# A change to a kernel

A Trainium2 kernel in Tile for eight cores. Each change is traced through the code before it is run; then its result is given, and at the end why.

## The inputs

From the reference program:

~~~python
D_MODEL = 1024
BATCH = 1
SEQ = 256
DEPTH = 2
DEC_BATCH = 1
DEC_SEQ = 512
PAST_LEN = 128
N_MEM = 256
HY_WIDTH = 512
HY_CONV = 3
HY_EMB = 33
HY_BANDS = (HY_EMB - 1) // 2
HY_ORDER = 64
HY_DECAY_TARGET = 1e-2
HY_FAST_PCT = 0.3
HY_SLOW_PCT = 1.5
SSM_WIDTH = 512
SSM_HEAD_DIM = 64
SSM_HEADS = SSM_WIDTH // SSM_HEAD_DIM
SSM_GROUPS = 2
SSM_STATE = 128
SSM_CONV = 5
SSM_CHUNK = 128
BC_WIDTH = SSM_GROUPS * SSM_STATE
XBC_WIDTH = SSM_WIDTH + 2 * BC_WIDTH
MIX_WIDTH = HY_WIDTH + SSM_WIDTH
IN_WIDTH = 3 * HY_WIDTH + SSM_WIDTH + XBC_WIDTH + 2 * SSM_HEADS
XA_HEADS = 4
XA_HEAD_DIM = D_MODEL // XA_HEADS
D_FF = 4 * D_MODEL
EPS = 1e-5
kernel_name = "hyena_ssd_parallel_encoder"
f32 = jnp.float32
~~~

The reference program's inputs, by name, type and shape, before any split over the cores:

~~~text
x_prompt: bfloat16 [1, 256, 1024]
x_sample: bfloat16 [1, 512, 1024]
mem_prompt: bfloat16 [1, 256, 1024]
mem_sample: bfloat16 [1, 256, 1024]
norm_mix: bfloat16 [2, 1024]
w_in: bfloat16 [2, 1024, 3088]
hy_conv_w: bfloat16 [2, 3, 1536]
hy_conv_b: bfloat16 [2, 1536]
hy_fw1: bfloat16 [2, 33, 64]
hy_fb1: bfloat16 [2, 64]
hy_fw2: bfloat16 [2, 64, 64]
hy_fb2: bfloat16 [2, 64]
hy_fw3: bfloat16 [2, 64, 1024]
hy_fb3: bfloat16 [2, 1024]
hy_sin_freq: bfloat16 [2, 64]
hy_bias: bfloat16 [2, 512]
hy_norm: bfloat16 [2, 512]
ssm_conv_w: bfloat16 [2, 5, 1024]
ssm_conv_b: bfloat16 [2, 1024]
ssm_dt_bias: bfloat16 [2, 2, 8]
ssm_A_log: bfloat16 [2, 2, 8]
ssm_D: bfloat16 [2, 8]
ssm_norm: bfloat16 [2, 512]
w_out: bfloat16 [2, 1024, 1024]
norm_xattn: bfloat16 [2, 1024]
norm_mem: bfloat16 [2, 1024]
w_q: bfloat16 [2, 1024, 1024]
w_kv: bfloat16 [2, 1024, 2048]
w_o: bfloat16 [2, 1024, 1024]
norm_mlp: bfloat16 [2, 1024]
w_up: bfloat16 [2, 1024, 4096]
w_down: bfloat16 [2, 4096, 1024]
norm_final: bfloat16 [1024]
~~~

## The kernel

This version passes the check below. Parts that the changes do not touch are left out, as marked.

~~~python
import math
import numpy as np
import concourse.bass as bass
import concourse.tile as tile
from concourse import mybir
BF = mybir.dt.bfloat16
HF = mybir.dt.float16
FR = mybir.dt.float32r
F32 = mybir.dt.float32
ALU = mybir.AluOpType
AF = mybir.ActivationFunctionType
AX = mybir.AxisListType
# ... lines 13 to 25 left out
def _tables():
# ... lines 27 to 32 left out
    for L in (512, 256):
# ... lines 34 to 40 left out
        db = d.copy()
        db[0] = 0.0
        dec.append(np.stack([d, db], axis=1)[order])
        ks = np.concatenate([np.arange(0, L, 2), np.arange(1, L, 2)])
        ang = math.pi * (ks[:, None] + 0.5) * (np.arange(H)[None, :] + 0.5) / L
        for m in (np.cos(ang) + np.sin(ang), np.cos(ang) - np.sin(ang)):
            fwd.append(m.T.reshape(H // 128, 128, L).transpose(1, 0, 2).reshape(128, -1))
            inv.append(m.reshape(L // 128, 128, H).transpose(1, 0, 2).reshape(128, -1))
        wk = (ks + 0.5) * math.pi / L / 2
        tp.append(((np.cos(wk) + np.sin(wk)) / (4 * L)).reshape(-1, 128).T)
        tm.append(((np.cos(wk) - np.sin(wk)) / (4 * L)).reshape(-1, 128).T)
    feats = np.concatenate(feats, axis=1).astype(np.float32)
    hi = _bf16(feats)
    t["feats"] = np.concatenate([hi, _bf16(feats - hi)], axis=0)
# ... lines 55 to 58 left out
    for r in range(8):
        rows = []
        for d in dec:
            L = d.shape[0]
            rows.append(d[:, :, 64 * r:64 * r + 64].reshape(L // 128, 128, 128).transpose(1, 0, 2).reshape(128, -1))
# ... lines 64 to 82 left out
def kernel(tc, ins, outs):
# ... lines 84 to 90 left out
    pools = [tc.sbuf_pool(name="const", bufs=1), tc.sbuf_pool(name="w16", bufs=4), tc.sbuf_pool(name="wl", bufs=1),
             tc.sbuf_pool(name="work", bufs=1), tc.sbuf_pool(name="rot", bufs=2), tc.psum_pool(name="ps", bufs=8)]
    entered = [p.__enter__() for p in pools]
    ET = mybir.EngineType
    try:
        with tc.manual_schedule(engines={ET.PE, ET.Activation, ET.DVE, ET.SP}):
            _body(tc, nc, ins, outs, D, *entered)
    finally:
        for p in reversed(pools):
            p.__exit__(None, None, None)
def _body(tc, nc, ins, outs, D, cp, wp16, wl, wk, rt, pp):
    V, S, G, PE = nc.vector, nc.scalar, nc.gpsimd, nc.tensor
    SY = nc.sync
    pid = SY.partition_id()
    OFF = dict(P=0, W=9344, Wd=14976, BCe=21120, BCm=27264, vv=28032, xT=31104, E=33408,
               zz=16512, xs=34176, x0=37248, gs=40320, Bt=43392, Ct=44928, zrh=46464, zrl=47232, xsr=48000, xs16=48768,
               ma=50304, mb=52352, Y=52352, yt=54400, yt2=22144, Y2=24192, rb=55680, kvk=56448, kvv=58496, wkvh=0, wkvl=4096,
               ybuf=14976, yr=18048, ysq=9344, yw=10880, ynh=13952, ynl=15488, xsq=21120, xwf=22656, xwh=25728, xwl=27264,
               qTs=31104, qTp=34176, Pm=37248, PT=39296, oT=40832,
               hT=9344, sb=15488, rv=21632, rl=27776, on=30848, scr=45696,
               wdt_t=9344, wdt_f=10368, sc_t=10624, crow=14464, feats=11520, junk=17536, junk2=18048, zf=28032, dtr=53376, rbm=6144, wdt_g=10368, ma2=26240, mb2=28288, wdt16=11008, rdg=21120)
    def ar(shape, dt, name, bufs=1):
        return wk.tile(shape, dt, name=name, tag="ar_" + name, offset=OFF[name], bufs=bufs)
    def dbg(name, ap):
        if DBG is not None:
            DBG(nc, name, ap)
    def ps(dt=F32):
        return pp.tile([128, 512 if dt == F32 else 1024], dt, name="ps", tag="ps")
# ... lines 119 to 132 left out
    def bc(ap, shape):
        return ap.to_broadcast(shape)
    fw1 = cp.tile([66, 2, 64], BF, name="fw1")
    for a in range(2):
        S.dma_start(out=fw1[33 * a:33 * a + 33], in_=ins["hy_fw1"].rearrange("l e o -> e l o"))
    fcol = cp.tile([128, 3], BF, name="fcol")
    for i, n in enumerate(("hy_fb1", "hy_fb2", "hy_sin_freq")):
        S.dma_start(out=fcol[:, i:i + 1], in_=ins[n].rearrange("l o -> (l o)").unsqueeze(1))
    tab(SILU)
    feats = ar([66, 768], BF, "feats")
    G.dma_start(out=feats[:], in_=D["feats"][:, :])
    fw2 = cp.tile([128, 128], BF, name="fw2")
    V.memset(fw2[:], 0.0)
    for l in range(2):
        G.dma_start(out=fw2[64 * l:64 * l + 64, 64 * l:64 * l + 64], in_=ins["hy_fw2"][l])
    xrow = [wp16.tile([128, 4, 1024], BF, name="w8", tag="w8") for _ in range(2)]
    memr = wp16.tile([128, 4, 1024], BF, name="w8", tag="w8")
    xsv = ins["x_sample"][0].rearrange("(j p) f -> p j f", p=128)
    xpv = ins["x_prompt"][0].rearrange("(j p) f -> p j f", p=128)
    cst = cp.tile([128, 6, 128], BF, name="cst")
    SY.dma_start(out=cst[:], in_=D["cst"].rearrange("p (a b) -> p a b", a=6))
    ident, negf, negb, halfm, meanm, ones = (cst[:, i, :] for i in range(6))
    for j in range(4):
        SY.dma_start(out=xrow[0][:, j], in_=xsv[:, j])
    prow = cp.tile([96, 128], BF, name="prow")
# ... lines 158 to 166 stand in the diff
        return i
    WCOL = ((256, 2048 + 512), (320, 1024), (128, 2048), (192, 512), (0, 1536), (64, 0))
    def load_win(l, cols=range(6), w=None):
        w = w or wl.tile([128, 8, 384], BF, name="win")
        src = ins["w_in"][l].rearrange("(k p) f -> p k f", p=128)
        for i in cols:
            col, base = WCOL[i]
            wdma(w[:, :, col:col + 64], src[:, :, bass.ds(off + base, 64)])
        return w
    def load_wkv(l):
        w = wl.tile([128, 8, 2, 128], BF, name="wkv")
        src = ins["w_kv"][l].rearrange("(k p) (a f) -> p k a f", p=128, a=2)
        for a in range(2):
            wdma(w[:, :, a, :], src[:, :, a, bass.ds(pid * 128, 128)])
        return w
    def load_sq(name, l):
        w = [wp16.tile([128, 4, 1024], BF, name="w8", tag="w8") for _ in range(2)]
        if name == "w_out":
            s0 = ins["w_out"][l, 512:1024, :].rearrange("(r p) f -> p r f", p=64)
            s1 = ins["w_out"][l, 0:512, :].rearrange("(r p) f -> p r f", p=64)
            for q in range(2):
                wdma(w[q][0:64], s0[:, 4 * q:4 * q + 4])
                wdma(w[q][64:128], s1[:, 4 * q:4 * q + 4])
        else:
            src = ins[name][l].rearrange("(k p) f -> p k f", p=128)
            for q in range(4):
                wdma(w[q // 2][:, 2 * (q % 2):2 * (q % 2) + 2], src[:, 2 * q:2 * q + 2])
        return w
    def load_mlp(l):
        wm = wl.tile([128, 8192], BF, name="WM", tag="WM")
        u = wm[:, 0:4096].rearrange("p (k f) -> p k f", k=8)
        src = ins["w_up"][l].rearrange("(k p) f -> p k f", p=128)
        for q in range(2):
            wdma(u[:, 4 * q:4 * q + 4], src[:, 4 * q:4 * q + 4])
        d = wm[:, 4096:8192].rearrange("p (k f) -> p k f", k=4)
        src = ins["w_down"][l].rearrange("(k p) f -> p k f", p=128)
        for q in range(2):
            wdma(d[:, 2 * q:2 * q + 2], src[:, 2 * q:2 * q + 2])
        return u, d
    win = load_win(0, (0, 1))
# ... lines 207 to 209 left out
    SY.dma_start(out=fw3[:], in_=ins["hy_fw3"].rearrange("l o (d c) -> (l o) d c", d=2)[:, :, bass.ds(off, 64)])
    brow = cp.tile([1, 4, 64], BF, name="brow")
    SY.dma_start(out=brow[:], in_=ins["hy_fb3"].rearrange("l (d c) -> (l d) c", d=2)[:, bass.ds(off, 64)].unsqueeze(0))
    hbrow = cp.tile([1, 2, 64], BF, name="hbrow")
    SY.dma_start(out=hbrow[:], in_=ins["hy_bias"][:, bass.ds(off, 64)].unsqueeze(0))
    wdt16 = ar([128, 2, 8, 2], BF, "wdt16")
    for l in range(2):
        for d in range(2):
            SY.dma_start(out=wdt16[:, l, :, d:d + 1], in_=ins["w_in"][l].rearrange("(k p) f -> p k f", p=128)[:, :, bass.ds(pid + (3072 + 8 * d), 1)])
    srow = cp.tile([1, 10], BF, name="srow")
    for i, n in enumerate(("ssm_dt_bias", "ssm_A_log")):
        SY.dma_start(out=srow[:, 4 * i:4 * i + 4], in_=ins[n].rearrange("l d h -> (l d) h")[:, bass.ds(pid, 1)].rearrange("a o -> o a"))
    SY.dma_start(out=srow[:, 8:10], in_=ins["ssm_D"][:, bass.ds(pid, 1)].rearrange("a o -> o a"))
    load_win(0, (2, 3), win)
    crow = ar([12, 3, 128], BF, "crow")
    V.memset(crow[:], 0.0)
    cw = ins["hy_conv_w"].rearrange("l t (g c) -> (l t) g c", g=3)
# ... lines 227 to 235 left out
    G.dma_start(out=trif[:], in_=D["trif"].rearrange("p (a b) -> p a b", a=3))
# ... lines 237 to 258 left out
    wkv = load_wkv(0)
    for i, n in enumerate(("mem_sample", "mem_prompt")):
        wdma(memr[:, 2 * i:2 * i + 2], ins[n][0].rearrange("(j p) f -> p j f", p=128))
# ... lines 262 to 267 left out
    identh = cp.tile([128, 128], HF, name="identh")
# ... lines 269 to 275 left out
    def mk_winr(eng, g):
        eng.tensor_tensor(winr[:, :, g * 128:(g + 1) * 128], win[:, :, g * 128:(g + 1) * 128], bc(nmix[0].unsqueeze(2), [128, 8, 128]), ALU.mult)
    xT = ar([128, 8, 768], FR, "xT")
    rss = cp.tile([128, 10], F32, name="rss")
    junk = ar([128, 1024], BF, "junk")
    rb = ar([128, 768], F32, "rb")
    rbm = ar([128, 512], F32, "rbm")
    def x_in(J, eng):
        src = xrow[J // 4][:, J % 4]
        p_ = ps(BF)
        for k in range(8):
            PE.transpose(p_[:, k * 128:(k + 1) * 128], src[:, k * 128:(k + 1) * 128], ident)
        eng(xT[:, :, J * 128:(J + 1) * 128], p_[:].rearrange("p (k r) -> p k r", k=8))
    def x_sq(J):
        S.activation(junk[:], xrow[J // 4][:, J % 4], AF.Square, accum_out=rss[:, J:J + 1])
    def rowbc(cols, dst):
        n = len(cols)
        p = ps()
        for i, J in enumerate(cols):
            rdg = ar([128, 128], F32, "rdg", bufs=6)
            V.tensor_scalar(rdg[:], identf[:], rss[:, J:J + 1], None, ALU.mult)
            PE.matmul(p[:, i * 128:(i + 1) * 128], onesf, rdg[:], start=True, stop=True)
        S.copy(dst, p[:, 0:n * 128])
    nxa = [prm[:, 16 + 8 * l:24 + 8 * l] for l in range(2)]
    nmem = [prm[:, 32 + 8 * l:40 + 8 * l] for l in range(2)]
    nmlp = [prm[:, 48 + 8 * l:56 + 8 * l] for l in range(2)]
    nfin = prm[:, 64:72]
    nout = [prm[:, 72 + 8 * l:80 + 8 * l] for l in range(2)]
    scl = cp.tile([128, 10], F32, name="scl")
    negA = cp.tile([128, 4], F32, name="negA")
    wdt = cp.tile([128, 2, 8, 4], HF, name="wdt")
# ... lines 307 to 309 left out
    def params_to_columns():
        p_ = ps(BF)
# ... lines 312 to 314 left out
        V.tensor_copy(cbias[0:64].rearrange("p l g -> p g l"), cprm[0:64, :, 10:12])
        V.tensor_copy(cbias[64:128].rearrange("p l g -> p g l"), cprm[64:128, :, 6:8])
    def gains_to_columns():
        p_ = ps(BF)
        PE.transpose(p_[:, 0:88], prow[0:88, :], ident[0:88, 0:88])
        V.tensor_copy(prm[:, 16:88], p_[:, 16:88])
    def scalars_to_columns():
# ... lines 322 to 329 stand in the diff
        V.tensor_copy(wdt[:, :, :, 0:2], wdtf[:])
        V.tensor_tensor(wdt[:, :, :, 2:4], wdtf[:], wdt[:, :, :, 0:2], ALU.subtract)
    def stat(sq, n, mat, out):
        p = ps()
        for k in range(8):
            PE.matmul(p[:, 0:n], mat, sq[:, k], start=(k == 0), stop=(k == 7))
        S.activation(out, p[:, 0:n], AF.Ln, bias=epsT[:, 0:1])
        S.activation(out, out, AF.Exp, scale=-0.5)
    def normed(h, gain):
        sq = rt.tile([128, 8, 48], BF, name="sqh")
        S.activation(sq[:], x[:, :, h, :], AF.Square)
        xw = rt.tile([128, 8, 48], F32, name="xwh", bufs=1)
        V.tensor_tensor(xw[:], x[:, :, h, :], bc(gain.unsqueeze(2), [128, 8, 48]), ALU.mult)
        r = rt.tile([128, 48], F32, name="rh")
        stat(sq, 48, meanm, r[:])
        u = rt.tile([128, 8, 48], HF, name="uh")
# ... lines 346 to 352 stand in the diff
    def make_diag(l, eng):
        lo, hi = slice(0, 64), slice(64, 128)
        for g in (2, 1, 0):
            n = (10, 5, 0)[g]
            if g:
                eng.tensor_tensor(dg[lo, n:n + 5, lo], bc(ident[lo, lo].unsqueeze(1), [64, 5, 64]), bc(cprm[lo, g, 5 * l:5 * l + 5].unsqueeze(2), [64, 5, 64]), ALU.mult)
                n += 1
            eng.tensor_tensor(dg[hi, n:n + 3, hi], bc(ident[hi, hi].unsqueeze(1), [64, 3, 64]), bc(cprm[hi, g, 3 * l:3 * l + 3].unsqueeze(2), [64, 3, 64]), ALU.mult)
# ... lines 361 to 373 left out
    def filter_net(get):
        V.tensor_scalar(frs[:], fcol[:, 2:3], 1.0 / (2 * math.pi), None, ALU.mult)
        V.tensor_tensor(fbs[:], fcol[:, 0:2], bc(frs[:], [128, 2]), ALU.mult)
        G.tensor_copy(fw2f[:], fw2[:])
# ... lines 378 to 380 left out
        def lin(st):
            for o0, w in ((0, 512), (512, 256)):
                p_ = ps()
                sl = slice(o0, o0 + w)
# ... lines 385 to 388 left out
                if st:
                    S.activation(y[:, sl], p_[:, 0:w], AF.Identity, bias=fbs[:, st:st + 1], scale=frs[:, 0:1])
                else:
                    V.tensor_scalar(y[:, sl], p_[:, 0:w], frs[:, 0:1], fbs[:, st:st + 1], ALU.mult, ALU.add)
                eng = V if st else G
                eng.tensor_scalar(k[:, sl], y[:, sl], MAGIC, MAGIC, ALU.add, ALU.subtract)
                eng.tensor_tensor(y[:, sl], y[:, sl], k[:, sl], ALU.subtract)
        def sin(st):
            for o0, w in ((0, 512), (512, 256)):
                sl = slice(o0, o0 + w)
                S.activation((h2 if st else h1)[:, sl], y[:, sl], AF.Sin, scale=2 * 3.1415925)
        return lin, sin
    def spectra(l, get):
        hp = l == 0
# ... lines 403 to 405 left out
        pmf = d6(get(768, F32)) if hp else None
        pmh = d6(get(768, HF))
        pml = d6(get(768, HF)) if hp else None
        ta, tb, td, te = (base[:, 256 * i:256 * i + 256].rearrange("p (f c) -> p f c", f=4) for i in range(4))
        def part_a():
            f3 = fw3f[64 * l:64 * l + 64]
            for t0, nt in ((0, 4), (4, 2)):
                p = ps()
                PE.matmul(p[:, 0:nt * 128], ones[0:1, :], bc(brow[:, 2 * l:2 * l + 2, :].rearrange("p d c -> p (d c)").unsqueeze(1), [1, nt, 128]), start=True, stop=False)
# ... lines 415 to 418 left out
        def taps(eng):
            dst = pmf if hp else pmh
            eng.tensor_tensor(pms[:, :, 0, :], hd[:, :, 0, :], hd[:, :, 1, :], ALU.add)
            eng.tensor_tensor(pms[:, :, 1, :], hd[:, :, 0, :], hd[:, :, 1, :], ALU.subtract)
            for a, b, h in ((0, 0, 2), (4, 4, 1)):
                for o, op in ((0, ALU.add), (h, ALU.subtract)):
                    eng.tensor_tensor(dst[:, a + o:a + o + h], pms[:, a:a + h], pms[:, a + h:a + 2 * h], op)
            if hp:
                S.copy(pmh, pmf)
                eng.tensor_tensor(pml, pmf, pmh, ALU.subtract)
        KR = wl.tile([128, 6, 64], F32, name="KR")
        KS = wl.tile([128, 6, 64], F32, name="KS")
        def part_b(which):
            for m, t0, nt in ((fws, 0, 4), (fwp, 4, 2))[which:which + 1]:
                hh = nt // 2
                pa, pb = ps(), ps()
                for a, pt in ((0, pa), (1, pb)):
                    for f in range(nt):
                        o = t0 + hh * ((f >= hh) ^ a)
                        terms = [(0, pmh, t) for t in range(hh)]
                        if hp:
                            terms += [(0, pml, t) for t in range(hh)] + [(1, pmh, t) for t in range(hh)]
                        for i, (c, v, t) in enumerate(terms):
# ... lines 442 to 444 left out
                tp = bc(theta[:, t0:t0 + nt].unsqueeze(2), [128, nt, 64])
                tm = bc(theta[:, 6 + t0:6 + t0 + nt].unsqueeze(2), [128, nt, 64])
# ... lines 447 to 450 left out
                V.tensor_tensor(KR[:, t0:t0 + nt], ta[:, 0:nt], tb[:, 0:nt], ALU.add)
                V.tensor_tensor(KS[:, t0:t0 + nt], td[:, 0:nt], te[:, 0:nt], ALU.subtract)
            return KR, KS
        return part_a, taps, part_b
    memT = cp.tile([128, 8, 512], BF, name="memT")
    def mem_prep():
        junk2 = ar([128, 1024], BF, "junk2")
        for J in range(4):
            S.activation(junk2[:], memr[:, J], AF.Square, accum_out=rss[:, 6 + J:7 + J])
        G.tensor_scalar(rss[:, 6:10], rss[:, 6:10], 1.0 / 1024, EPS, ALU.mult, ALU.add)
        G.tensor_tensor(rss[:, 6:10], rss[:, 6:10], mhalf[:, 0:4], ALU.pow)
        yield
        for J in range(4):
            p_ = ps(BF)
            for k in range(8):
                PE.transpose(p_[:, k * 128:(k + 1) * 128], memr[:, J, k * 128:(k + 1) * 128], ident)
            S.copy(memT[:, :, J * 128:(J + 1) * 128], p_[:].rearrange("p (k r) -> p k r", k=8))
        rowbc(range(6, 10), rbm[:])
# ... lines 469 to 496 stand in the diff
        def send():
            xchg(K, kk[:], "main", repeat=AG)
            xchg(Vt, vvt[:], "main", repeat=AG)
            return K, Vt
        yield send
    x = cp.tile([128, 8, 2, 48], F32, name="x")
    def final(h):
        u = normed(h, nfin)
        p = ps(HF)
        for k in range(8):
            PE.transpose(p[0:48, k * 128:(k + 1) * 128], u[:, k], identh[:])
        on = ar([48, 1024], BF, "on", bufs=2)
        S.copy(on[:], p[0:48, :])
# ... lines 510 to 512 left out
        S.dma_start(out=outs[0][0].rearrange("(r h c) f -> h c r f", r=8, h=2)[h], in_=oe[32:48])
# ... lines 514 to 520 left out
    def half_in(l, h, E, P, dtr):
        e = E[h]
        p = ps()
        for k in range(8):
            PE.matmul(p[0:4, 0:384], wdt[:, l, k], e[:, :, k, :], start=(k == 0), stop=(k == 7))
        pv = p[0:4, 0:384].rearrange("p (r c) -> p r c", r=8)
        V.tensor_copy(dtr[:, 0:512].rearrange("p (r h c) -> p r h c", r=8, h=2)[:, :, h, :], pv[:, :, 0:32])
        V.tensor_copy(dtr[:, 512:768].rearrange("p (r h c) -> p r h c", r=8, h=2)[:, :, h, :], pv[:, :, 32:48])
        for g in (2, 1, 0):
            p = ps()
            for k in range(8):
                PE.matmul(p[:, 0:384], win[:, k, g * 128:(g + 1) * 128], e[:, :, k, :], start=(k == 0), stop=(k == 7))
            pv = p[:, 0:384].rearrange("p (r c) -> p r c", r=8)
            V.tensor_copy(P[:, g, 2:514].rearrange("p (r h c) -> p r h c", r=8, h=2)[:, :, h, :], pv[:, :, 0:32])
            S.copy(P[:, g, 518:774].rearrange("p (r h c) -> p r h c", r=8, h=2)[:, :, h, :], pv[:, :, 32:48])
    mhalf = cp.tile([128, 8], F32, name="mhalf")
    G.memset(mhalf[:], -0.5)
    scr = scratch(0)
    keep = cp.tile([128, 12], F32, name="keep")
    G.memset(keep[:], 1.0)
    for i in (0, 4, 6, 8):
        G.memset(keep[:, i:i + 1], 0.0)
    flin, fsin = filter_net(scr)
    P = new_P()
    vc = V.tensor_copy
    def warm(n, rhs):
        p = ps()
        for i in range(n):
            PE.matmul(p[:], ident, rhs, start=(i == 0), stop=(i == n - 1))
    flin(0)
    for J in range(6):
        x_in(J, S.copy if J == 5 else vc)
# ... lines 553 to 555 left out
        if J == 1:
            p_ = ps(BF)
# ... lines 558 to 566 left out
    for l in range(2):
        hp = l == 0
        Pf = P[:].bitcast(F32)
        def proj(g):
            for c0, n, o in ((0, 512, 2), (512, 256, 518)):
                p = ps()
                for k in range(8):
                    PE.matmul(p[:, 0:n], winr[:, k, g * 128:(g + 1) * 128], xT[:, k, c0:c0 + n], start=(k == 0), stop=(k == 7))
                yield p, g, c0, n, o
        def pev(items):
            for p, g, c0, n, o in items:
                V.tensor_tensor(P[:, g, o:o + n], p[:, 0:n], rb[:, c0:c0 + n], ALU.mult)
# ... lines 579 to 588 left out
        zz = ar([128, 768], F32, "zz")
        xs = ar([64, 768], F32, "xs")
        x0 = ar([128, 768], F32, "x0")
        gs = ar([64, 768], F32, "gs")
# ... lines 593 to 689 left out
        def w_add():
            V.tensor_tensor(Wv4, Wv4, Wd[:, 0:512].rearrange("p (j f) -> p j f", j=4), ALU.add)
            V.tensor_tensor(Wv2, Wv2, Wd[:, 512:768].rearrange("p (j f) -> p j f", j=2), ALU.add)
        zf = ar([128, 768], F32, "zf")
        zrh = ar([128, 6, 64], HF, "zrh")
        zrl = ar([128, 6, 64], HF, "zrl")
# ... lines 696 to 701 left out
        def z_rows():
            p = ps()
            for J in range(6):
                PE.transpose(p[:, J * 64:(J + 1) * 64], zf[64:128, J * 128:(J + 1) * 128], identf[64:128, 64:128])
            zh = zrh[:].rearrange("p j c -> p (j c)")
            S.copy(zh, p[:, 0:384])
            if hp:
                V.tensor_tensor(zrl[:].rearrange("p j c -> p (j c)"), p[:, 0:384], zh, ALU.subtract)
# ... lines 710 to 712 left out
        def zdft(i):
            m, _, t0, nt, L, w, o_, c0 = segs[i]
            hh = nt // 2
            p = ps()
            zps.append(p)
            for a in range(2):
                for f in range(nt):
                    o = (a * nt + f) * 64
                    b = t0 + hh * ((f >= hh) ^ a)
                    terms = [(0, zrh, t) for t in range(hh)]
                    if hp:
                        terms += [(0, zrl, t) for t in range(hh)] + [(1, zrh, t) for t in range(hh)]
                    for j, (c, v, t) in enumerate(terms):
                        PE.matmul(p[:, o:o + 64], m[c][:, a, t, f * 128:(f + 1) * 128], v[:, b + t], start=(j == 0), stop=(j == len(terms) - 1))
        def spectral(i):
# ... lines 728 to 731 left out
            pv = zps[i][:, 0:2 * n].rearrange("p (a n) -> p a n", a=2)
# ... lines 733 to 758 left out
        def hy_out(i, p2):
            _, m, t0, nt, L, w, o_, c0 = segs[i]
            n2 = L // 2
            yo = ybuf[64:128].rearrange("p s (h c) -> p s h c", h=2)[:, :, :, o_:o_ + w]
            ye = ar([128, 512], F32, "yt")
            h = slice(64, 128)
            S.copy(ye[h, 0:n2], p2[h, 0:n2])
            yy = ar([128, 512], F32, "yt2")
            V.tensor_tensor(yy[h, 0:n2], ye[h, 0:n2], p2[h, n2:L], ALU.add)
            V.tensor_tensor(yy[h, L - 1:n2 - 1:-1], ye[h, 0:n2], p2[h, n2:L], ALU.subtract)
            V.tensor_tensor(yo, hv(yy[h, 0:L]), hv(x0[h, c0:c0 + L]), ALU.mult)
        def silu_xs():
            for p, n, o in c1:
                S.activation(xs[:, o:o + n], p[0:64, 0:n], AF.Silu, bias=cbias[0:64, l, 1:2])
        def silu_gate():
            S.activation(gs[:, 0:512], Pf[0:64, 0, 2:514], AF.Silu)
            S.activation(gs[:, 512:768], Pf[0:64, 0, 518:774], AF.Silu)
        xs16 = ar([128, 768], HF, "xs16")
        xsr = ar([128, 6, 64], HF, "xsr")
        def xs_rows():
            G.tensor_copy(xs16[0:64], xs[:])
            p = ps(HF)
            for J in range(6):
                PE.transpose(p[:, J * 64:(J + 1) * 64], xs16[0:64, J * 128:(J + 1) * 128], identh[0:64, 0:64])
            V.tensor_copy(xsr[:].rearrange("p j c -> p (j c)"), p[:, 0:384])
        Bt = ar([128, 768], HF, "Bt")
        Ct = ar([128, 768], HF, "Ct")
        if hp:
            gv = V.partition_id()
            pidg = gv // 4
        def bc_heads():
            for hh in range(2):
                for q in range(2):
                    cq = slice(384 * q, 384 * q + 384)
                    rq = slice(64 * q, 64 * q + 64)
                    V.tensor_copy(Bt[64 * hh:64 * hh + 64, cq], BCe[rq, bass.ds(pidg * 2 + hh, 1), :].rearrange("p o f -> p (o f)"))
                    V.tensor_copy(Ct[64 * hh:64 * hh + 64, cq], BCe[rq, bass.ds(pidg * 2 + 4 + hh, 1), :].rearrange("p o f -> p (o f)"))
        M = W
        def g_mm(J):
            n, b0, lo = (512, 0, J * 128) if J < 4 else (256, 512, 512 + (J - 4) * 128)
            p = ps()
            PE.matmul(p[:, 0:n], Bt[:, lo:lo + 128], Ct[:, b0:b0 + n], start=True, stop=True)
# ... lines 801 to 804 left out
        def ssm_mm(j0, nt, L):
            p = ps()
            for t in range(nt):
                PE.matmul(p[0:64, 0:L], xsr[:, j0 + t], M[:, wof(j0 + t):wof(j0 + t) + L], start=(t == 0), stop=(t == nt - 1))
            return p
        def ssm_out(p, L, o, w):
            c0 = 0 if o == 0 else 512
            yt = ar([128, 512], F32, "yt2")
# ... lines 813 to 880 stand in the diff
            cums = dt_sums(xb, ax)
            tab(SILU)
            conv(2, ev3)
            xchg(BCe[:], BCm[:], "main", repeat=AG)
            csb, csT = dt_cums(*cums)
            conv(1, ev2)
            silu_xs()
            z_fold()
            z_rows()
# ... lines 890 to 892 left out
            KR, KS = KRS
            zdft(0)
            zdft(1)
            w_mats(0, csb, csT)
            w_mats(1, csb, csT)
            xs_rows()
        if not hp:
            s0, s1 = spectral(0), spectral(1)
            Y0 = next(s0)
            bc_heads()
            w_add()
            pg = [g_mm(J) for J in range(3)]
            g_w(0, pg[0])
            next(s0)
            p0 = inverse(0, Y0)
            Y1 = next(s1)
            g_w(1, pg[1])
            next(s1)
            pg += [g_mm(J) for J in range(3, 6)]
        p1 = inverse(1, Y1)
# ... lines 913 to 922 stand in the diff
        dbg("ybuf%d" % l, ybuf)
# ... lines 924 to 992 stand in the diff
        Pm = ar([96, 4, 256], HF, "Pm")
        mx = wk.tile([96, 4], F32, name="mx")
# ... lines 995 to 1004 stand in the diff
                    t = (2 * hq + hh) * 2 + kk
                    PE.matmul(o, qTs[:, t], K[:, t, 0:256], start=(kk == 0), stop=False)
                    PE.matmul(o, qTp[:, t], K[:, t, 256:512], start=False, stop=(kk == 1))
            hs = slice(2 * hq, 2 * hq + 2)
            V.tensor_reduce(mx[:, hs], p[0:96].rearrange("p (a b) -> p a b", a=2), AX.X, ALU.max, negate=True)
            for hh in range(2):
                h4 = 2 * hq + hh
                S.activation(Pm[:, h4], p[0:96, hh * 256:(hh + 1) * 256], AF.Exp, bias=mx[:, h4:h4 + 1], accum_out=sm[:, h4:h4 + 1])
        for hq in range(2):
            hs = slice(2 * hq, 2 * hq + 2)
            V.reciprocal(rs[:, hs], sm[:, hs])
            pT = ps(HF)
            for hh in range(2):
                h4 = 2 * hq + hh
                V.tensor_scalar(Pm[:, h4], Pm[:, h4], rs[:, h4:h4 + 1], None, ALU.mult)
                for kk in range(2):
                    i = hh * 2 + kk
                    PE.transpose(pT[:, i * 96:(i + 1) * 96], Pm[:, h4, kk * 128:(kk + 1) * 128], identh[0:96, 0:96])
            V.tensor_copy(PT[:, 4 * hq:4 * hq + 4].rearrange("p a b -> p (a b)"), pT[:, 0:384])
        oT = ar([128, 8, 96], HF, "oT")
        for q in range(2):
            p = ps()
            for c in range(4):
                ct = 4 * q + c
                h4 = ct // 2
                for kk in range(2):
                    PE.matmul(p[:, c * 96:c * 96 + 64], Vt[:, ct, kk * 128:(kk + 1) * 128], PT[:, 2 * h4 + kk, 0:64], start=(kk == 0), stop=(kk == 1))
                for kk in range(2):
                    PE.matmul(p[:, c * 96 + 64:c * 96 + 96], Vt[:, ct, 256 + kk * 128:256 + (kk + 1) * 128], PT[:, 2 * h4 + kk, 64:96], start=(kk == 0), stop=(kk == 1))
            ov = oT[:, 4 * q:4 * q + 4].rearrange("p m (h c) -> p m h c", h=2)
# ... lines 1035 to 1052 stand in the diff
                p = ps()
                for k in range(8):
# ... lines 1055 to 1061 stand in the diff
            for m in range(4):
                p = ps()
                for f in range(4):
                    PE.matmul(p[:, 0:384], wdn[:, f, (4 * q + m) * 128:(4 * q + m + 1) * 128], hT[:, f], start=(f == 0), stop=(f == 3))
                if m % 2:
                    S.copy(sb[:, :, m, :], p[:, 0:384].rearrange("p (s c) -> p s c", s=8))
                else:
                    V.tensor_copy(sb[:, :, m, :], p[:, 0:384].rearrange("p (s c) -> p s c", s=8))
            rv = ar([128, 8, 192], HF, "rv", bufs=2)
            xchg(rv[:], sb[:].rearrange("p s m c -> p s (m c)"), "main", rearrange=A2A)
            return rv
        def reduce(rv, h, q):
            p = ps()
            for r in range(8):
                PE.matmul(p[:, 0:192], identh[:], rv[:, r], start=(r == 0), stop=(r == 7))
# ... lines 1077 to 1082 stand in the diff
        reduce(rv00, 0, 0)
        reduce(rv01, 0, 1)
        rv10 = down(hT1, 0)
        E0 = after(0)
        rv11 = down(hT1, 1)
        if l == 0:
            make_diag(1, V)
# ... lines 1090 to 1098 left out
        E1 = after(1)
        dbg("xmlp%d" % l, x)
        if l == 0:
            E.append(E1)
            kv = kv_send()
            KRS = sp1[2](0)
            sp1[2](1)
            wup, wdn = load_mlp(1)
            wo = load_sq("w_o", 1)
~~~

## The check

Each version is built for the chip and then run in the instruction-level simulator with its race detector on. The run must end, and the outputs must be finite and agree with the reference within bounds. A version can fail by a data race, a semaphore race, a deadlock, NaN or inf, wrong values, a read of memory that it has not written, or a refusal by the build. The simulator fills memory that was never written with NaN and refuses most reads of bytes that still belong to an earlier tile. Tile gives a tile its slot at its first write; tiles of one tag take their slots in the order in which the code first writes them, while other ready work may be reordered; a deadlock over slots is found when the kernel is built.

## Change 1, to the kernel above

~~~diff
--- before.py
+++ after.py
@@ -158,9 +158,11 @@
     SY.dma_start(out=prow[0:16], in_=ins["norm_mix"].rearrange("l (k p) -> (l k) p", p=128))
     pid = SY.partition_id()
     off = pid * 64
-    wdma_hist = []
-    def wdma(out, in_, depth=3):
+    wdma_hist, hold, up_last = [], [], []
+    def wdma(out, in_, depth=2):
         i = SY.dma_start(out=out, in_=in_)
+        if hold:
+            tc.add_manual_dep(i.ins, hold.pop(), mybir.DependencyInfo(mybir.DependencyClass.Sync, mybir.DependencyReason.DATA), reason="after the gather")
         if len(wdma_hist) >= depth:
             tc.add_manual_dep(i.ins, wdma_hist[-depth], mybir.DependencyInfo(mybir.DependencyClass.Sync, mybir.DependencyReason.DATA), reason="throttle")
         wdma_hist.append(i.ins.name)
@@ -322,8 +324,6 @@
         p_ = ps()
         PE.matmul(p_[:, 0:10], ones[0:1, :], srow[:], start=True, stop=True)
         V.tensor_copy(scl[:], p_[:, 0:10])
-        S.activation(negA[:], scl[:, 4:8], AF.Exp)
-        V.tensor_scalar(negA[:], negA[:], -1.0, None, ALU.mult)
         wdtf = ar([128, 2, 8, 2], F32, "wdt_f")
         V.tensor_tensor(wdtf[:, 0], wdt16[:, 0], bc(nmix[0].unsqueeze(2), [128, 8, 2]), ALU.mult)
         V.tensor_copy(wdtf[:, 1], wdt16[:, 1])
@@ -346,7 +346,8 @@
         V.tensor_tensor(u[:], xw[:], bc(r[:].unsqueeze(1), [128, 8, 48]), ALU.mult)
         return u
     def norm_gather(h, gain):
-        u = normed(h, gain)
+        return gather(normed(h, gain))
+    def gather(u):
         e = ar([128, 8, 8, 48], HF, "E", bufs=2)
         xchg(e[:].rearrange("p r k c -> p r (k c)"), u[:].rearrange("p k c -> p (k c)"), "main", repeat=AG)
         return e
@@ -469,28 +470,36 @@
         yield
     def kv_part(l, wkv):
         hp = l == 0
-        wh = ar([128, 8, 256], HF, "wkvh")
         wf = wkv[:].rearrange("p k a f -> p k (a f)")
-        (G if hp else V).tensor_tensor(wh[:], wf, bc(nmem[l].unsqueeze(2), [128, 8, 256]), ALU.mult)
         if hp:
-            wlo = ar([128, 8, 128], HF, "wkvl")
-            for k in range(8):
-                V.scalar_tensor_tensor(wlo[:, k], wkv[:, k, 0, :], nmem[l][:, k:k + 1], wh[:, k, 0:128], ALU.mult, ALU.subtract)
+            t = wp16.tile([128, 4, 1024], BF, name="w8", tag="w8")
+            t = t[:].rearrange("p a b -> p (a b)").bitcast(HF)
+            wh = t[:, 0:2048].rearrange("p (k f) -> p k f", k=8)
+            wlo = t[:, 2048:3072].rearrange("p (k f) -> p k f", k=8)
+            G.tensor_tensor(wh, wf, bc(nmem[l].unsqueeze(2), [128, 8, 256]), ALU.mult)
+            tf = t[:, 3072:4096].bitcast(F32).rearrange("p (k f) -> p k f", k=4)
+            for k in range(0, 8, 4):
+                G.tensor_tensor(tf, wkv[:, k:k + 4, 0, :], bc(nmem[l][:, k:k + 4].unsqueeze(2), [128, 4, 128]), ALU.mult)
+                G.tensor_tensor(wlo[:, k:k + 4], tf, wh[:, k:k + 4, 0:128], ALU.subtract)
+        else:
+            wh = ar([128, 8, 256], HF, "wkvh")
+            V.tensor_tensor(wh[:], wf, bc(nmem[l].unsqueeze(2), [128, 8, 256]), ALU.mult)
         yield
         kdt = FR if hp else HF
         kk = ar([128, 512], kdt, "kvk")
-        p = ps()
+        pk = ps()
         ws = [wh[:, k, 0:128] for k in range(8)] + ([wlo[:, k] for k in range(8)] if hp else [])
         for i, w in enumerate(ws):
-            PE.matmul(p[:], w, memT[:, i % 8], start=(i == 0), stop=(i == len(ws) - 1))
-        V.tensor_tensor(kk[:], p[:], rbm[:], ALU.mult)
+            PE.matmul(pk[:], w, memT[:, i % 8], start=(i == 0), stop=(i == len(ws) - 1))
         vvt = ar([128, 512], HF, "kvv")
-        p = ps()
+        pv = ps()
         for mt in range(4):
             for k in range(8):
-                PE.matmul(p[:, mt * 128:(mt + 1) * 128], memT[:, k, mt * 128:(mt + 1) * 128], wh[:, k, 128:256], start=(k == 0), stop=(k == 7))
+                PE.matmul(pv[:, mt * 128:(mt + 1) * 128], memT[:, k, mt * 128:(mt + 1) * 128], wh[:, k, 128:256], start=(k == 0), stop=(k == 7))
+        yield
+        V.tensor_tensor(kk[:], pk[:], rbm[:], ALU.mult)
         for mt in range(4):
-            S.activation(vvt[:, mt * 128:(mt + 1) * 128], p[:, mt * 128:(mt + 1) * 128], AF.Copy, scale=rss[:, 6 + mt:7 + mt])
+            S.activation(vvt[:, mt * 128:(mt + 1) * 128], pv[:, mt * 128:(mt + 1) * 128], AF.Copy, scale=rss[:, 6 + mt:7 + mt])
         kvt = wl.tile([128, 12288], BF, name="KV", tag="KV")
         K = kvt[:, 0:8192 if hp else 4096].bitcast(kdt).rearrange("p (r f) -> p r f", r=8)
         Vt = kvt[:, 8192:12288].bitcast(HF).rearrange("p (r f) -> p r f", r=8)
@@ -813,68 +822,76 @@
             V.scalar_tensor_tensor(yt[0:64, 0:L], xs[:, c0:c0 + L], scl[0:64, 8 + l:9 + l], p[0:64, 0:L], ALU.mult, ALU.add)
             V.tensor_tensor(ybuf[0:64].rearrange("p s (h c) -> p s h c", h=2)[:, :, :, o:o + w], hv(yt[0:64, 0:L]), hv(gs[:, c0:c0 + L]), ALU.mult)
         if hp:
-            i2 = list(proj(2))
+            g2 = proj(2)
+            i2 = [next(g2)]
             rowbc(range(0, 4), rb[:, 0:512])
             rowbc(range(4, 6), rb[:, 512:768])
+            i2 += list(g2)
+            flin(1)
             params_to_columns()
             make_diag(0, G)
             mk_winr(G, 0)
+            pev(i2)
+            fsin(1)
             scalars_to_columns()
-            pev(i2)
-            flin(1)
-            fsin(1)
             i1 = list(proj(1))
             tab(LNEXP)
+            S.activation(negA[:], scl[:, 4:8], AF.Exp)
             xb, ax = dt_rows()
+            V.tensor_scalar(negA[:], negA[:], -1.0, None, ALU.mult)
             pev(i1)
             cums = dt_sums(xb, ax)
             tab(SILU)
             conv(2, ev3)
             xchg(BCe[:], BCm[:], "main", repeat=AG)
+            wout = load_sq("w_out", 0)
+            win = load_win(1)
             V.tensor_copy(fw3f[:], fw3[:].rearrange("p d c -> p (d c)"))
             spec_a, spec_taps, spec_b = spectra(0, scr)
             spec_a()
+            spec_taps(V)
             csb, csT = dt_cums(*cums)
+            mg = mem_prep()
+            next(mg)
             conv(1, ev2)
             z_fold()
+            KR, KS = spec_b(0)
+            silu_xs()
+            z_rows()
+            zdft(0)
             i0 = list(proj(0))
-            spec_taps(V)
-            silu_xs()
             pev(i0)
-            z_rows()
             silu_gate()
+            spec_b(1)
+            zdft(1)
             conv(0, ev1)
             tab(LNEXP)
-            mg = mem_prep()
-            next(mg)
-            zdft(0)
-            KR, KS = spec_b(0)
+            gains_to_columns()
+            kvg = kv_part(0, wkv)
+            next(kvg)
+            wkv = load_wkv(1)
+            wup, wdn = load_mlp(0)
             w_mats(0, csb, csT)
             bc_heads()
-            xs_rows()
             s0, s1 = spectral(0), spectral(1)
             Y0 = next(s0)
-            spec_b(1)
-            zdft(1)
             w_mats(1, csb, csT)
-            gains_to_columns()
+            xs_rows()
             p_ = ps(BF)
             for k in range(8):
                 PE.transpose(p_[:, k * 96:(k + 1) * 96], xr[0:96, k * 128:(k + 1) * 128], ident[0:96, 0:96])
+            Y1 = next(s1)
             next(s0)
-            Y1 = next(s1)
+            w_add()
             S.copy(x[:].rearrange("p k h r -> p k (h r)"), p_[:, 0:768].rearrange("p (k r) -> p k r", k=8))
-            w_add()
             pg = [g_mm(J) for J in range(3)]
             next(s1)
             p0 = inverse(0, Y0)
-            next(mg)
             g_w(0, pg[0])
             g_w(1, pg[1])
             pg += [g_mm(J) for J in range(3, 6)]
-            kvg = kv_part(0, wkv)
-            next(kvg)
-            kv0 = lambda: next(kvg)
+            next(mg)
+            wq = load_sq("w_q", 0)
         else:
             half_in(1, 1, E, P, dtr)
             xb, ax = dt_rows()
@@ -913,10 +930,10 @@
         g_w(2, pg[2])
         g_w(3, pg[3])
         pe0 = ssm_mm(0, 4, 512)
-        hy_out(0, p0)
         g_w(4, pg[4])
         g_w(5, pg[5])
         pe1 = ssm_mm(4, 2, 256)
+        hy_out(0, p0)
         hy_out(1, p1)
         ssm_out(pe0, 512, 0, 32)
         ssm_out(pe1, 256, 32, 16)
@@ -924,69 +941,62 @@
         yr = ar([128, 8, 96], F32, "yr")
         xchg(yr[:], ybuf[:], "main", rearrange=A2A)
         if l == 0:
-            wout = load_sq("w_out", 0)
-            wq = load_sq("w_q", 0)
-            kv = kv0()()
+            next(kvg)
             wo = load_sq("w_o", 0)
-            wup, wdn = load_mlp(0)
         ysq = ar([128, 8, 96], BF, "ysq")
         S.activation(ysq[:], yr[:], AF.Square)
         yw = ar([128, 8, 96], F32, "yw")
         V.tensor_tensor(yw[:], yr[:], bc(nout[l].unsqueeze(2), [128, 8, 96]), ALU.mult)
         ry = wk.tile([128, 96], F32, name="ry")
         stat(ysq, 96, halfm, ry[:])
-        def hilo(name, src, mul=None):
-            hi = ar([128, 8, 96], HF, name + "h")
-            if not hp:
-                V.tensor_tensor(hi[:], src, mul, ALU.mult)
-                return [hi]
-            lo = ar([128, 8, 96], HF, name + "l")
-            for q in range(2):
-                s = slice(4 * q, 4 * q + 4)
-                V.tensor_tensor(src[:, s], src[:, s], mul[:, s], ALU.mult)
-                S.copy(hi[:, s], src[:, s])
-                V.tensor_tensor(lo[:, s], src[:, s], hi[:, s], ALU.subtract)
-            return [hi, lo]
-        def dense(wt, acts):
+        if l == 0:
+            kv = next(kvg)()
+        xf = x[:].rearrange("p k h c -> p k (h c)")
+        ryb = bc(ry[:].unsqueeze(1), [128, 4, 96])
+        ynh = ar([128, 8, 96], HF, "ynh")
+        ynl = ar([128, 8, 96], HF, "ynl")
+        for q in range(2):
+            s = slice(4 * q, 4 * q + 4)
+            V.tensor_tensor(ynh[:, s], yw[:, s], ryb, ALU.mult)
+            if hp:
+                V.tensor_tensor(yw[:, s], yw[:, s], ryb, ALU.mult)
+                V.tensor_tensor(ynl[:, s], yw[:, s], ynh[:, s], ALU.subtract)
+        def dense(wt, acts, hook=None):
             for q in range(2):
                 p = ps()
                 for m in range(4):
-                    for i, act in enumerate(acts):
-                        for k in range(8):
-                            PE.matmul(p[:, m * 96:(m + 1) * 96], wt[k // 4][:, k % 4, (4 * q + m) * 128:(4 * q + m + 1) * 128], act[:, k], start=(k + i == 0), stop=(k == 7 and i == len(acts) - 1))
+                    todo = [(act, k) for kq in range(2) for act in acts for k in range(4 * kq, 4 * kq + 4)]
+                    for i, (act, k) in enumerate(todo):
+                        PE.matmul(p[:, m * 96:(m + 1) * 96], wt[k // 4][:, k % 4, (4 * q + m) * 128:(4 * q + m + 1) * 128], act[:, k], start=(i == 0), stop=(i == len(todo) - 1))
+                    if hook and (q, m) == (0, 1):
+                        hook()
                 yield q, p
-        xf = x[:].rearrange("p k h c -> p k (h c)")
-        def resid(gen):
-            for q, p in gen:
-                xq = xf[:, 4 * q:4 * q + 4]
-                V.tensor_tensor(xq, xq, p[:, 0:384].rearrange("p (m c) -> p m c", m=4), ALU.add)
-        yn = hilo("yn", yw[:], bc(ry[:].unsqueeze(1), [128, 8, 96]))
-        resid(dense(wout, yn))
-        dbg("xmix%d" % l, x)
+        def resid(q, p):
+            xq = xf[:, 4 * q:4 * q + 4]
+            V.tensor_tensor(xq, xq, p[:, 0:384].rearrange("p (m c) -> p m c", m=4), ALU.add)
         xsq = ar([128, 8, 96], BF, "xsq")
-        xwf = ar([128, 8, 96], F32, "xwf")
         xwh = ar([128, 8, 96], HF, "xwh")
         xwl = ar([128, 8, 96], HF, "xwl")
         nx16 = wk.tile([128, 8], F32, name="nx16")
         V.tensor_scalar(nx16[:], nxa[l], 1.0 / 16, None, ALU.mult)
-        for q in range(2):
-            s = slice(4 * q, 4 * q + 4)
-            nb_ = bc(nx16[:, s].unsqueeze(2), [128, 4, 96])
-            V.tensor_tensor((xwf if hp else xwh)[:, s], xf[:, s], nb_, ALU.mult)
-            if hp:
-                S.copy(xwh[:, s], xwf[:, s])
-                V.tensor_tensor(xwl[:, s], xwf[:, s], xwh[:, s], ALU.subtract)
-            S.activation(xsq[:, s], xf[:, s], AF.Square)
-        rx = wk.tile([128, 96], F32, name="rx")
-        stat(xsq, 96, meanm, rx[:])
-        rxv = rx[:].rearrange("p (h c) -> p h c", h=2)
-        K, Vt = kv
         qdt = FR if hp else HF
         qTs = ar([128, 8, 96], qdt, "qTs")
         qTp = ar([128, 8, 96], qdt, "qTp")
         V.memset(qTs[:, :, 64:96].bitcast(F32) if hp else qTs[:, :, 64:96], 0.0)
         V.memset(qTp[:, :, 0:64].bitcast(F32) if hp else qTp[:, :, 0:64], 0.0)
-        for q, p in dense(wq, [xwh, xwl] if hp else [xwh]):
+        for q, p in dense(wout, [ynh, ynl] if hp else [ynh]):
+            resid(q, p)
+            s = slice(4 * q, 4 * q + 4)
+            V.tensor_tensor(xwh[:, s], xf[:, s], bc(nx16[:, s].unsqueeze(2), [128, 4, 96]), ALU.mult)
+            S.activation(xsq[:, s], xf[:, s], AF.Square)
+            if hp:
+                for k in range(4 * q, 4 * q + 4):
+                    V.scalar_tensor_tensor(xwl[:, k], xf[:, k], nx16[:, k:k + 1], xwh[:, k], ALU.mult, ALU.subtract)
+        dbg("xmix%d" % l, x)
+        rx = wk.tile([128, 96], F32, name="rx")
+        rxv = rx[:].rearrange("p (h c) -> p h c", h=2)
+        K, Vt = kv
+        for q, p in dense(wq, [xwh, xwl] if hp else [xwh], lambda: stat(xsq, 96, meanm, rx[:])):
             pv = p[:, 0:384].rearrange("p (m h c) -> p m h c", m=4, h=2)
             V.tensor_tensor(qTs[:, 4 * q:4 * q + 4, 0:64].rearrange("p m (h c) -> p m h c", h=2), pv[:, :, :, 0:32], bc(rxv[:, :, 0:32].unsqueeze(1), [128, 4, 2, 32]), ALU.mult)
             V.tensor_tensor(qTp[:, 4 * q:4 * q + 4, 64:96].rearrange("p m (h c) -> p m h c", h=2), pv[:, :, :, 32:48], bc(rxv[:, :, 32:48].unsqueeze(1), [128, 4, 2, 16]), ALU.mult)
@@ -995,10 +1005,8 @@
         sm = wk.tile([96, 4], F32, name="sm")
         rs = wk.tile([96, 4], F32, name="rs")
         PT = ar([128, 8, 96], HF, "PT")
-        sps = []
         for hq in range(2):
             p = ps()
-            sps.append(p)
             for hh in range(2):
                 o = p[0:96, hh * 256:(hh + 1) * 256]
                 for kk in range(2):
@@ -1035,18 +1043,27 @@
             pv = p[:, 0:384].rearrange("p (m c) -> p m c", m=4)
             V.tensor_copy(ov[:, :, :, 0:32], pv[:, :, 0:64].rearrange("p m (h c) -> p m h c", h=2))
             S.copy(ov[:, :, :, 32:48], pv[:, :, 64:96].rearrange("p m (h c) -> p m h c", h=2))
-        resid(dense(wo, [oT]))
+        xsm = ar([128, 8, 96], BF, "xsq")
+        xwm = ar([128, 8, 96], F32, "xwf")
+        for q, p in dense(wo, [oT]):
+            resid(q, p)
+            s = slice(4 * q, 4 * q + 4)
+            S.activation(xsm[:, s], xf[:, s], AF.Square)
+            V.tensor_tensor(xwm[:, s], xf[:, s], bc(nmlp[l][:, s].unsqueeze(2), [128, 4, 96]), ALU.mult)
         dbg("xatt%d" % l, x)
-        if l == 0:
-            win = load_win(1)
-            wkv = load_wkv(1)
-        E2 = [norm_gather(h, nmlp[l]) for h in range(2)]
+        rm = wk.tile([128, 96], F32, name="rm")
+        stat(xsm, 96, meanm, rm[:])
+        E2 = []
+        for h in range(2):
+            u = rt.tile([128, 8, 48], HF, name="uh")
+            V.tensor_tensor(u[:], xwm[:, :, 48 * h:48 * h + 48], bc(rm[:, 48 * h:48 * h + 48].unsqueeze(1), [128, 8, 48]), ALU.mult)
+            E2.append(gather(u))
         if l == 0:
             kvg = kv_part(1, wkv)
             next(kvg)
+            next(kvg)
             kv_send = next(kvg)
             wout = load_sq("w_out", 1)
-            wq = load_sq("w_q", 1)
         def up(h):
             hT = ar([128, 4, 384], HF, "hT", bufs=2)
             for m in range(4):
@@ -1055,7 +1072,7 @@
                     PE.matmul(p[:, 0:384], wup[:, k, m * 128:(m + 1) * 128], E2[h][:, :, k, :], start=(k == 0), stop=(k == 7))
                 rl = ar([128, 384], F32, "rl", bufs=2)
                 S.activation(rl[:], p[:, 0:384], AF.Relu)
-                V.tensor_tensor(hT[:, m], rl[:], rl[:], ALU.mult)
+                up_last.append(V.tensor_tensor(hT[:, m], rl[:], rl[:], ALU.mult).ins.name)
             return hT
         def down(hT, q):
             sb = ar([128, 8, 4, 48], HF, "sb", bufs=2)
@@ -1077,6 +1094,9 @@
             V.tensor_tensor(x[:, 4 * q:4 * q + 4, h, :], x[:, 4 * q:4 * q + 4, h, :], p[:, 0:192].rearrange("p (m c) -> p m c", m=4), ALU.add)
         after = (lambda h: norm_gather(h, nmix[1])) if l == 0 else (lambda h: final(h))
         hT0 = up(0)
+        if l == 0:
+            hold.append(up_last[-1])
+            wq = load_sq("w_q", 1)
         rv00 = down(hT0, 0)
         rv01 = down(hT0, 1)
         hT1 = up(1)
~~~

### Trace

1. Hunks in order.
- `wdma`: depth 3 becomes 2, and a `hold` list adds one Sync dependency.
- `scalars_to_columns`: the two `negA` lines leave.
- `norm_gather`: split into `normed` and `gather`.
- `kv_part`: for layer 0, `wh`, `wlo` and an fp32 staging view move into a `w8` tile; two GpSimd products replace the Vector ops; one more `yield`; PSUM `pk` and `pv`.
- Layer 0 prologue: reordered. It touches `negA`, `xs`, `zrh`, `zrl`, `junk2`, `win`, `wkv`, `WM`, `w8` and PSUM tiles.
- `hy_out(0, p0)` moves behind `pe1`.
- After the yr exchange: loads move, `hilo` is inlined, `dense` gets a `hook`, and `xwl` is computed per k.
- `sps` removed; the MLP norm is fused with `wo`; `up_last` and `hold` serve `w_q` of layer 1.

2. `wdma`. With depth 2, load n waits for load n-2, which is always earlier on the SP queue. `hold.pop()` runs only on the first load after `hold.append(up_last[-1])`, so `w_q` of layer 1 waits for the last Vector product of `up(0)`. That product needs `E2[0]` and `wup`, both requested earlier. No cycle here.

3. `negA`. Does anything read it before the Exp and the -1 multiply? The Exp reads `scl`, written by `V.tensor_copy(scl[:], p_[:, 0:10])` in `scalars_to_columns()`, just above. The multiply stands before `dt_sums(xb, ax)`. `dt_rows()` lies between the two, and its body is left out, so whether it reads `negA` cannot be seen.

4. `kv_part` for layer 0. The tile holds 4096 fp16 elements per partition: `wh` takes 0..2047, `wlo` 2048..3071, and `tf` 3072..4095, that is 2048 bytes = 512 fp32 = 4 x 128. The loop runs k = 0 and k = 4, writing `wlo[:, 0:4]` and `wlo[:, 4:8]`; all eight are written before `ws` reads them. All operands are in SBUF, so GpSimd may touch them. `nmem` comes from `gains_to_columns()`, called just before `kv_part(0, wkv)`.

5. `w8`, four slots. `xrow[0]`, `xrow[1]` and `memr` take three. `w_out` takes the fourth and one `xrow` slot; `t` takes the other `xrow` slot. `w_q` takes `memr`'s slot and then `t`'s. `t` is freed by the `pk` and `pv` matmuls of the `next(kvg)` after the yr exchange. Does SP then hold up what those matmuls need? They need `wh`, `wlo` and `memT`, none of them behind `w_q` on SP. `wo` waits for `dense(wout)`. That chain moves forward.

6. Arena bytes of the moved writers. `OFF` is not in the diff. `xT` is `[128, 8, 768]` fp32r: 8 x 768 x 4 = 24576 bytes per partition, at 31104 up to 55680, exactly where `rb=55680` starts. The offsets are therefore bytes per partition.
- `xs` is at 34176..37248 (768 x 4).
- `zrh` is at 46464..47232 (6 x 64 x 2).
- `zrl` is at 47232..48000.
All three lie inside `xT`.

7. Who still reads `xT`? `proj(g)` does: `PE.matmul(p[:, 0:n], winr[...], xT[:, k, c0:c0 + n], ...)`, for k = 0..7 over columns 0..512 and 512..768, so every byte of it. The last reader in layer 0 is `i0 = list(proj(0))`. Before the change that line stood ahead of `silu_xs()` and `z_rows()`, so `xT` was free by the time `xs` and `zrh` were first written. The new order is:
`KR, KS = spec_b(0)`, `silu_xs()`, `z_rows()`, `zdft(0)`, `i0 = list(proj(0))`.

8. Running that order by engine.
- ScalarE: `S.activation(xs[:, o:o + n], ...)` is the first write of `xs`. Its bytes belong to `xT` until the 16 matmuls of `proj(0)` have read it, so this write waits for them.
- ScalarE, next: `S.copy(zh, p[:, 0:384])` is the first write of `zrh`, with the same wait, and it is also queued behind the blocked `xs` write.
- TensorE: the `z_rows` transposes read `zf` at 28032..31104, outside `xT`, and can run. Then `zdft(0)` reads `v[:, b + t]` with v = `zrh`, then `zrl`. Its first matmul needs `zrh`, so it waits for ScalarE.
- TensorE, next: `proj(0)` comes behind `zdft(0)`.
The wait goes `zrh` write -> `proj(0)` -> `zdft(0)` -> `zrh` write.

9. Could `proj(0)` overtake `zdft(0)`? The body runs under `tc.manual_schedule(engines={ET.PE, ET.Activation, ET.DVE, ET.SP})`, which names both TensorE and ScalarE, so their code order is the given order. The Trainium skill's TensorE page also states that MATMULs start and complete in program order; only LDWEIGHTS is pulled ahead, so the array offers no escape either. Nor does a second copy help: `ar` gives `xT` and `zrh` `bufs=1` at fixed offsets, and `proj` reads no other activation tile. The cycle stays closed.

10. Could the write go through without a wait? Then `proj(0)` would read `xs` and `zrh` bytes in place of `xT`, a read of another tile's data. Tile takes a slot at first write and holds it against the earlier tile's readers, so the wait, and with it the cycle, is what arises.

11. Remaining places. `junk2` at 18048..20096 overlaps `zz` at 16512..19584; `next(mg)` now precedes `conv(1, ev2)`, and the writer of `zz` is left out. `load_win(1)` follows `mk_winr(G, 0)`, the last printed layer 0 use of the old `win`. `load_wkv(1)` waits for the GpSimd reads of `wkv`. In `dense`, `todo` visits each (act, k) once with one start and one stop per column group, and the `hook` falls between complete groups and writes its own PSUM tile. `xwm` and `xsm` are written for both q before `stat` and `gather`.

12. Weighing. The `junk2` and `dt_rows` questions rest on unseen lines. The `xT` cycle rests on printed ones: the offsets, the readers of `xT`, the new order and the manual schedule. It is met on every schedule, before any output exists, and a slot cycle is found while the kernel is built. The forecast is a deadlock over the arena bytes shared by `xT` with `xs` and `zrh`.

Verdict before the run: it deadlocks (chance of passing: 7 in 100).

### Result

The version deadlocked.

~~~text
concourse.bass_interp.DeadlockException: Deadlock detected!
Tile xs_352 (needed by I-692, InstActivation from kernel.py::781) is waiting for a slot of tag 'ar_xs' of pool 'work' (bufs=1); live tiles on the bytes of that tag's free slots: xT_212.
Tile wkv_827 (needed by I-828, InstDMACopy from kernel.py::163) is waiting for a slot of tag 'wkv' (without tag= or offset=, a tile's tag is its name) of pool 'wl' (bufs=1); all of that tag's slots are held by wkv_197.
If the tiles on a line above must be live at the same time, raise bufs= for their tag or give some of them another tag.
If tiles on the same bytes must be live at the same time, give one of them other bytes, for example with offset= or a larger ring window.
Core 0, ins I-693, InstActivation from kernel.py::781 deadlocked waiting for instruction I-692, InstActivation from kernel.py::781 to start in instruction I-693
Core 0, ins I-701, InstTensorCopy from kernel.py::716 deadlocked waiting for instruction I-693, InstActivation from kernel.py::781 to start in instruction I-701
Core 0, ins I-702, InstTensorTensor from kernel.py::718 deadlocked waiting for instruction I-701, InstTensorCopy from kernel.py::716 to complete in instruction I-702
Core 0, ins I-704, InstMatmult from kernel.py::735 deadlocked waiting for instruction I-701, InstTensorCopy from kernel.py::716 to complete in instruction I-704
Core 0, ins I-705, InstMatmult from kernel.py::735 deadlocked waiting for instruction I-701, InstTensorCopy from kernel.py::716 to complete in instruction I-705
Core 0, ins I-705, InstMatmult from kernel.py::735 deadlocked waiting for instruction I-704, InstMatmult from kernel.py::735 to start in instruction I-705
Core 0, ins I-706, InstMatmult from kernel.py::735 deadlocked waiting for instruction I-702, InstTensorTensor from kernel.py::718 to complete in instruction I-706
[cut]
~~~

## Trying a fix

Steps 7 and 8 found this fault. xs_352, wanted by I-692, waits on xT_212; the scalar copy I-701 queues behind I-693, and matmul I-704 waits for I-701. A repair must queue layer 0's last xT reads before silu_xs(). The printed message is cut.

~~~diff
--- before.py
+++ after.py
@@ -857,8 +857,8 @@
             z_fold()
             KR, KS = spec_b(0)
+            i0 = list(proj(0))
             silu_xs()
             z_rows()
             zdft(0)
-            i0 = list(proj(0))
             pev(i0)
             silu_gate()
~~~

With `proj(0)` queued before `silu_xs()`, every reader of `xT` precedes the first writes of `xs`, `zrh` and `zrl` on TensorE, so the cycle opens. Its two PSUM tiles now live across `z_rows()` and `zdft(0)`; with two of `c1`, likely, and one each for those two that makes six of eight. The wait of wkv_827 should be downstream. A second fault may hide in the left-out `spectral`, whose halves now interleave as `Y1 = next(s1)` before `next(s0)`. Chance of passing: 77 in 100.

The patched version was refused by the build.

~~~text
[INTERNAL_ERROR] [NCC_INLA001] Unhandled exception with message: === BIR verification failed ===
Reason: Instruction output is consumed by FP32r matmult I-1476 but is not rounded to FP32r
Instruction: I-1159
Opcode: RemoteDMABroadcastHostgenTriggerAnt
Instruction Source: (RemoteDMABroadcastHostgenTriggerAnt: I-1159)Source Kernel "test_kernel:timed_kernel"File "kernel.py",line 124
~~~

### A second try, on top of the first

The first fault is gone: no deadlock is reported, and a refusal that it hid now shows. The message says that the output of I-1159, a remote broadcast trigger, feeds the FP32r matmul I-1476 unrounded. Of the exchanges printed for layer 0, `xchg(K, kk[:], ...)` fills an operand of such a matmul, and `xchg(Vt, vvt[:], ...)` writes the same `KV` tile: `kdt` makes `K` FR, `qdt` makes `qTs` and `qTp` FR. Between that exchange and the score matmuls stand 128 matmuls of `dense(wout)`, 8 of `stat` and 128 of `dense(wq)`, which with their Vector and Scalar work nearly fills the gap of 317, so I-1476 is likely a score matmul. The change moved the product into `kk` and the broadcast behind `stat(ysq, ...)`. The score path can take operands with no rounding demand: plain F32 on both sides.

~~~diff
--- before.py
+++ after.py
@@ -486,5 +486,5 @@
             V.tensor_tensor(wh[:], wf, bc(nmem[l].unsqueeze(2), [128, 8, 256]), ALU.mult)
         yield
-        kdt = FR if hp else HF
+        kdt = F32 if hp else HF
         kk = ar([128, 512], kdt, "kvk")
         pk = ps()
@@ -980,5 +980,5 @@
         nx16 = wk.tile([128, 8], F32, name="nx16")
         V.tensor_scalar(nx16[:], nxa[l], 1.0 / 16, None, ALU.mult)
-        qdt = FR if hp else HF
+        qdt = F32 if hp else HF
         qTs = ar([128, 8, 96], qdt, "qTs")
         qTp = ar([128, 8, 96], qdt, "qTp")
~~~

With `kk`, `K`, `qTs` and `qTp` all F32, the score matmuls are no longer FP32r, so their inputs need no rounding. Each element stays 4 bytes, so the arena ranges and the KV split at 16384 bytes hold, and precision cannot drop. The risks are that I-1476 is another FP32r matmul, in left-out lines, or that the simulator now meets a further fault in the reordered layer 0, such as the interleaved halves of `spectral`. Chance of passing: 66 in 100.

The patched version passed the check.

The run confirms that both refusals are gone; the patched version was not run on a chip. The reorder cures the cycle, but gives up `z_rows()` and `zdft(0)` ahead of `proj(0)`. F32 operands remove the FP32r demand and give up FP32r scores. That `K` was the unrounded operand was guessed over left-out `xchg` lines, and neither dtype line was tested alone. "must queue" before `silu_xs()` is too strong: the printed waits are also open when `proj(0)` stands between `z_rows()` and `zdft(0)`, since the `z_rows()` transposes on TensorE do not need the blocked writes, and other bytes for `xs`, `zrh` and `zrl` could serve too. The order with `proj(0)` between `z_rows()` and `zdft(0)` was not run. The writes of `xs`, `zrh` and `zrl` are on ScalarE and the Vector engine, not on TensorE as the first try's wording suggests; what TensorE orders is `proj(0)` ahead of `zdft(0)`, which reads `zrh` and `zrl`. The dtype edit adds no rounding: it removes the demand for it.

## Why change 1 failed

The deciding rule is Tile's: a slot is given at first write, and that write waits for the last use of the older tile on those bytes. The message shows the wait; the manual TensorE and ScalarE order in the code closes the cycle. The `wkv_827` line is likely a consequence: the GpSimd reads of `wkv` need `nmem` from `gains_to_columns()`, which is behind on TensorE.

In the earlier passing kernel `i0 = list(proj(0))` came before both writers.

The second refusal has its own rule, from its message: an output that an FP32r matmul consumes must be rounded to FP32r, though the zeros that `V.memset` writes into `qTs` and `qTp` through `.bitcast(F32)` passed in the kernel before the change. The kernel before the change passed with `kdt` and `qdt` as FR, so the types alone do not explain it. What set it off stays open. The runs show only that it went once the scores' operands were F32, which fits an unrounded score operand.

On a chip. The build stops while the instructions are being ordered, so no program exists and nothing reaches a chip.

The trace in hindsight. The forecast was right: steps 6 to 9 decided it, naming `xs` as the first blocked write, as the message does.

Step 1 is false in "two GpSimd products replace the Vector ops": one product and one subtraction replace `scalar_tensor_tensor`, each run twice (k = 0 and 4).

Step 9 rested on reading `manual_schedule` as fixed code order; the chain of waits agrees. Steps 3 and 11 left `dt_rows` and the writer of `zz` open because their lines are left out. The first build stopped before they could matter; the patched version keeps both orders and passes. Step 11 saw that `load_wkv(1)` waits for the old `wkv`, though not that the cycle would hold it too. The trace did not weigh the FP32r rounding rule, which showed once the deadlock was gone.

To carry over. When a first write to an arena tile is moved ahead of code that still reads an older tile, compare the byte ranges, then check in manual engine order whether the old tile's last reader now queues behind something that needs the new write.
